# A change to a kernel

A Trainium2 kernel in Tile. Each change is traced through the code before it is run; then its result is given, and at the end why.

## The inputs

From the reference program:

~~~python
D_MODEL = 1024
BATCH = 1
SEQ = 1024
DEPTH = 2
N_MIXERS = 2
CONV_WIDTH = 31
HGRN_HEADS = 8
HGRN_DK = D_MODEL // HGRN_HEADS
HGRN_DV = D_MODEL // HGRN_HEADS
FORGET_DIM = HGRN_HEADS * HGRN_DK
CHUNK = 64
D_FF = 4 * D_MODEL
N_CONV_LAYERS = (DEPTH + 1) // 2
N_HGRN_LAYERS = DEPTH // 2
EPS = 1e-6
kernel_name = "hybrid_conformer_hgrn2_adaln_encoder"
_drawn_inputs = setup_inputs
def setup_inputs(seed: int = 0) -> dict:
    key = jax.random.key(seed)
    ks = jax.random.split(key, 20)
    f32 = jnp.float32
    D = D_MODEL
    def nrm(k, shape, scale):
        return jax.random.normal(k, shape, f32) * scale
    return {
        "x": nrm(ks[0], (BATCH, SEQ, D), 1.0),
        "c": nrm(ks[1], (BATCH, D), 1.0),
        "norm1_g": 1.0 + nrm(ks[2], (DEPTH, D), 0.05),
        "norm2_g": 1.0 + nrm(ks[3], (DEPTH, D), 0.05),
        "ada_w": nrm(ks[4], (DEPTH, D, 6 * D), 0.5 * D ** -0.5),
        "ada_b": nrm(ks[5], (DEPTH, 6 * D), 0.01),
        "mlp_w1": nrm(ks[6], (DEPTH, D, D_FF), D ** -0.5),
        "mlp_w2": nrm(ks[7], (DEPTH, D_FF, D), D_FF ** -0.5),
        "conv_w_in": nrm(ks[8], (N_CONV_LAYERS, D, 2 * D), D ** -0.5),
        "conv_dw_w": nrm(ks[9], (N_CONV_LAYERS, CONV_WIDTH, D), CONV_WIDTH ** -0.5),
        "conv_dw_b": nrm(ks[10], (N_CONV_LAYERS, D), 0.01),
        "conv_ln_g": 1.0 + nrm(ks[11], (N_CONV_LAYERS, D), 0.05),
        "conv_ln_b": nrm(ks[12], (N_CONV_LAYERS, D), 0.01),
        "conv_w_out": nrm(ks[13], (N_CONV_LAYERS, D, D), D ** -0.5),
        "hgrn_w_in": nrm(ks[14], (N_HGRN_LAYERS, D, 5 * D), D ** -0.5),
        "hgrn_lb_logits": nrm(ks[15], (DEPTH, FORGET_DIM), 0.5),
        "hgrn_gn_g": 1.0 + nrm(ks[16], (N_HGRN_LAYERS, D), 0.05),
        "hgrn_w_out": nrm(ks[17], (N_HGRN_LAYERS, D, D), D ** -0.5),
        "final_g": 1.0 + nrm(ks[18], (D,), 0.05),
    }
def setup_inputs(seed=0):
    import zlib
    import numpy as np
    out = dict(_drawn_inputs(seed))
    spreads = {}
    factors = {'norm1_g': 3.638,
     'conv_dw_b': 8.0,
     'conv_ln_g': 4.896,
     'conv_ln_b': 8.0,
     'hgrn_lb_logits': 6.935,
     'hgrn_gn_g': 6.413}
    for name, (base, spread) in spreads.items():
        noise = np.random.default_rng([zlib.crc32(name.encode()), seed]).standard_normal(out[name].shape)
        drawn = base * np.exp(spread * noise) if base else spread * noise
        out[name] = __import__('jax').numpy.asarray(drawn.astype(out[name].dtype))
    for name, factor in factors.items():
        out[name] = (out[name] * factor).astype(out[name].dtype)
    return out
~~~

## The kernel

This version passes the check below. Parts that the changes do not touch are left out, as marked.

~~~python
import concourse.bass as bass
import numpy as np
from concourse import mybir
F32 = mybir.dt.float32
F32R = mybir.dt.float32r
U8 = mybir.dt.uint8
AF = mybir.ActivationFunctionType
ALU = mybir.AluOpType
P = 128
D = 1024
T = 1024
NB = D // P
H = 512
NH = 8
FF = 4 * D
FC = 4
NCHUNK = FF // P // FC
KW = 31
PAD = KW // 2
EPS = 1e-6
C = 128
NC = T // C
LEVELS = [1, 2, 4, 8, 16, 32, 64]
GATES = [[], [], [], [], [], [0], [1], [2], [3, 4, 5, 6, 7]]
TAPS = [(2, 12)] + [(3, 12)] * 5 + [(5, 10)] * 2
_VECS = [("c", 8), ("norm1_g", 16), ("norm2_g", 16), ("conv_dw_b", 8), ("conv_ln_g", 8), ("conv_ln_b", 8),
         ("hgrn_lb_logits", 16), ("hgrn_gn_g", 8), ("final_g", 8)]
VOFF = {}
# ... lines 29 to 32 left out
NVEC = _o
class K:
    def __init__(self, tc, ins, out):
        self.tc, self.nc, self.ins, self.out = tc, tc.nc, ins, out
        self.uid = 0
        self.turn = {"acc": 0, "aux": 0}
        self.pq = None
    def nm(self, s):
        self.uid += 1
        return f"{s}_{self.uid}"
    def t512(self, s="t"):
        return self.tp.tile([P, H], F32, tag="t", name=self.nm(s))
    def bank(self, tag):
        self.turn[tag] = (self.turn[tag] + 1) % 4
        pool = self.pq if self.pq is not None and self.turn[tag] == 3 else self.pp
        return pool.tile([P, H], F32, tag=tag, name=self.nm(tag))
    def acc(self):
        return self.bank("acc")
    def aux(self):
        return self.bank("aux")
    def plan(self):
        i = self.ins
        L = []
# ... lines 56 to 62 left out
        for l in range(2):
            if l == 1:
# ... lines 65 to 71 left out
                for b in range(NB):
                    L.append((("ho", b), col(i["hgrn_w_out"][0], b)))
            w1, w2 = i["mlp_w1"][l], i["mlp_w2"][l]
            def second(ch):
                for q in range(4):
                    L.append((("w2", l, ch, q),
                              w2[ch * FC * P:(ch + 1) * FC * P, q * 256:(q + 1) * 256].rearrange(
                                  "(k p) n -> p k n", p=P)))
            for ob in range(NCHUNK * FC):
                L.append((("w1", l, ob), col(w1, ob)))
                if ob % FC == 0 and ob > 0:
                    second(ob // FC - 1)
            second(NCHUNK - 1)
        self.wlist = L
        self.extra = {(k, b) for k in ("co", "ho") for b in range(3, NB)} | {("w2", l, NCHUNK - 1, 3) for l in range(2)}
        self.wnext = 0
        self.wready = {}
    def prep(self, upto):
        nc = self.nc
        while self.wnext <= min(upto, len(self.wlist) - 1):
            key, ap = self.wlist[self.wnext]
            raw = self.wp.tile([P, 1024], F32, tag="raw", name=self.nm("raw"), bufs=2)
            n = ap.shape[-1]
            nc.sync.dma_start(out=raw.rearrange("p (k n) -> p k n", n=n), in_=ap)
            x = key in self.extra
            wh, wl = ((self.sp if x else self.wp).tile([P, 1024], F32R, tag="a" if x else t, name=self.nm(t))
                      for t in ("wh", "wl"))
            nc.scalar.copy(out=wh, in_=raw)
            nc.vector.tensor_tensor(out=wl, in0=raw, in1=wh.bitcast(F32), op=ALU.subtract)
            self.wready[key] = (wh.rearrange("p (k n) -> p k n", n=n), wl.rearrange("p (k n) -> p k n", n=n))
            self.wnext += 1
    def weights(self, key, ahead=2):
        i = next(j for j, (k, _) in enumerate(self.wlist) if k == key)
        if ahead:
            self.prep(i + ahead)
        return self.wready[key]
    def mm3(self, ps, w, cols, acts):
        wh, wl = w
        n = len(acts)
        for k in range(n):
            hi, lo = acts[k][:, 0], acts[k][:, 1]
            self.nc.tensor.matmul(ps, wh[:, k, cols], hi, start=(k == 0), stop=False)
            self.nc.tensor.matmul(ps, wh[:, k, cols], lo, start=False, stop=False)
            self.nc.tensor.matmul(ps, wl[:, k, cols], hi, start=False, stop=(k == n - 1))
    def split(self, dst, src):
        self.nc.scalar.copy(out=dst[:, 0], in_=src)
        self.nc.vector.tensor_tensor(out=dst[:, 1], in0=src, in1=dst[:, 0].bitcast(F32), op=ALU.subtract)
    def setup(self):
        nc, cp = self.nc, self.cp
        self.ident = cp.tile([P, P], F32, name="ident")
        nc.sync.dma_start(out=self.ident, in_=self.ins["ident"])
        vt = self.t512("vt")
        nc.sync.dma_start(out=vt[0:NVEC, 0:256], in_=self.ins["vecs"])
        self.ones_d = cp.tile([P, P], F32, name="ones_d")
        nc.vector.memset(self.ones_d, 1.0 / D)
        self.ones_c = cp.tile([P, 1], F32, name="ones_c")
        nc.vector.memset(self.ones_c, 1.0)
        self.ones_m = cp.tile([P, P], F32, name="ones_m")
        nc.vector.memset(self.ones_m, 1.0)
        self.ones_h = cp.tile([P, 1], F32, name="ones_h")
        nc.vector.memset(self.ones_h, 1.0 / P)
        self.masks = cp.tile([P, len(LEVELS), P], U8, name="masks")
        self.mod = cp.tile([P, 2, 6, NB], F32, name="mod")
        self.AB = cp.tile([P, 2, 2, NB], F32, name="AB")
        ps = self.aux()
        nc.tensor.transpose(ps[:, 0:NVEC], vt[0:NVEC, 0:P], self.ident[0:NVEC, 0:NVEC])
        nc.tensor.transpose(ps[:, 128:224], vt[0:96, 128:256], self.ident[0:96, 0:96])
        self.vec = cp.tile([P, NVEC], F32, name="vec")
        nc.vector.tensor_copy(out=self.vec, in_=ps[:, 0:NVEC])
        self.adab = cp.tile([P, 96], F32, name="adab")
        nc.vector.tensor_copy(out=self.adab, in_=ps[:, 128:224])
        self.cond = cp.tile([P, NB], F32, name="cond")
        cc = self.V("c")
        nc.scalar.activation(out=self.cond, in_=cc, func=AF.Sigmoid)
        nc.vector.tensor_tensor(out=self.cond, in0=cc, in1=self.cond, op=ALU.mult)
    def V(self, name, layer=0):
        o = VOFF[name] + layer * NB
        return self.vec[:, o:o + NB]
    def setup_late(self):
        nc, cp = self.nc, self.cp
        st = self.sp.tile([P, T], F32, tag="mst", name="mst", bufs=1)
        nc.sync.dma_start(out=st[:, 0:len(LEVELS) * P], in_=self.ins["masks"])
        nc.vector.tensor_copy(out=self.masks.rearrange("p l t -> p (l t)"), in_=st[:, 0:len(LEVELS) * P])
        st = self.sp.tile([P, T], F32, tag="dwst", name="dwst", bufs=1)
        nc.sync.dma_start(out=st[0:KW, :], in_=self.ins["conv_dw_w"][0])
        ps = self.aux()
        for b in range(NB):
            nc.tensor.transpose(ps[:, b * KW:(b + 1) * KW], st[0:KW, b * P:(b + 1) * P], self.ident[0:KW, 0:KW])
        self.dw = cp.tile([P, NB, KW], F32, name="dw")
        nc.vector.tensor_copy(out=self.dw.rearrange("p b k -> p (b k)"), in_=ps[:, 0:NB * KW])
    def lower_bounds(self):
        nc, cp = self.nc, self.cp
        l0, l1 = self.V("hgrn_lb_logits", 0), self.V("hgrn_lb_logits", 1)
        w = cp.tile([P, 5, NB], F32, name="lbw")
        e = w[:, 0:2]
        nc.vector.tensor_tensor(out=w[:, 2], in0=l0, in1=l1, op=ALU.max)
        nc.vector.tensor_tensor(out=w[:, 0], in0=l0, in1=w[:, 2], op=ALU.subtract)
        nc.vector.tensor_tensor(out=w[:, 1], in0=l1, in1=w[:, 2], op=ALU.subtract)
        nc.scalar.activation(out=e, in_=e, func=AF.Exp)
        nc.vector.tensor_tensor(out=w[:, 2], in0=w[:, 0], in1=w[:, 1], op=ALU.add)
        nc.vector.reciprocal(out=w[:, 2], in_=w[:, 2])
        nc.vector.tensor_tensor(out=w[:, 0], in0=w[:, 0], in1=w[:, 2], op=ALU.mult)
        nc.vector.tensor_tensor(out=w[:, 1], in0=w[:, 1], in1=w[:, 2], op=ALU.mult)
        nc.vector.tensor_tensor(out=w[:, 1], in0=w[:, 0], in1=w[:, 1], op=ALU.add)
        nc.vector.tensor_tensor(out=w[:, 3], in0=w[:, 1], in1=w[:, 0], op=ALU.subtract)
        nc.vector.tensor_scalar(out=w[:, 4], in0=w[:, 3], scalar1=-1.0, scalar2=1.0, op0=ALU.mult, op1=ALU.add)
        self.lb, self.lbc = w[:, 3], w[:, 4]
    def ada(self, layer, part, bufs=1):
        nc, sp = self.nc, self.sp
        w = self.ins["ada_w"][layer].rearrange("(k p) n -> p k n", p=P)
        acc = sp.tile([P, D], F32, tag="adacc", name=self.nm("adacc"), bufs=1)
        for k in range(NB):
            raw = sp.tile([P, D], F32, tag="aw", name=self.nm("aw"), bufs=bufs)
            nc.sync.dma_start(out=raw, in_=w[:, k, part * D:(part + 1) * D])
            if k == 0:
                nc.vector.tensor_scalar(out=acc, in0=raw, scalar1=self.cond[:, 0:1], scalar2=None, op0=ALU.mult)
            else:
                nc.vector.scalar_tensor_tensor(out=acc, in0=raw, scalar=self.cond[:, k:k + 1], in1=acc,
                                               op0=ALU.mult, op1=ALU.add)
            if k < NB - 1:
                yield
        ps = self.aux()
        for b in range(NB):
            nc.tensor.matmul(ps[:, b:b + 1], acc[:, b * P:(b + 1) * P], self.ones_c, start=True, stop=True)
        o = (layer * 6 + part) * NB
        nc.vector.tensor_tensor(out=self.mod[:, layer, part], in0=ps[:, 0:NB], in1=self.adab[:, o:o + NB], op=ALU.add)
        if part in (1, 4):
            n = 0 if part == 1 else 1
            g = self.V("norm1_g" if part == 1 else "norm2_g", layer)
            nc.vector.scalar_tensor_tensor(out=self.AB[:, layer, n], in0=self.mod[:, layer, part], scalar=1.0, in1=g,
                                           op0=ALU.add, op1=ALU.mult)
        yield
    def adas(self, items, bufs=1):
        for layer, part in items:
            yield from self.ada(layer, part, bufs)
    def gcol(self, layer, part, b):
        return self.mod[:, layer, part, b:b + 1]
    def newton_rsqrt(self, r, v, q):
        nc = self.nc
        nc.scalar.activation(out=r, in_=v, func=AF.Sqrt)
        nc.vector.reciprocal(out=r, in_=r)
        nc.vector.tensor_tensor(out=q, in0=r, in1=r, op=ALU.mult)
        nc.vector.scalar_tensor_tensor(out=q, in0=v, scalar=-0.5, in1=q, op0=ALU.mult, op1=ALU.mult)
        nc.vector.scalar_tensor_tensor(out=r, in0=q, scalar=1.5, in1=r, op0=ALU.add, op1=ALU.mult)
    def rms(self, sqs):
        nc = self.nc
        ps = self.aux()
        n = len(sqs)
        for j in range(4):
            for i, sq in enumerate(sqs):
                nc.tensor.matmul(ps[:, j:j + 1], sq[:, j * P:(j + 1) * P], self.ones_d[:, 0:1],
                                 start=(i == 0), stop=(i == n - 1))
        w = self.rp.tile([P, 3, 4], F32, tag="r", name=self.nm("rw"))
        v, r, q = w[:, 0], w[:, 1], w[:, 2]
        nc.vector.tensor_scalar(out=v, in0=ps[:, 0:4], scalar1=EPS, scalar2=None, op0=ALU.add)
        self.newton_rsqrt(r, v, q)
        d = self.t512("d")
        out = self.aux()
        for j in range(4):
            c = slice(j * P, (j + 1) * P)
            nc.vector.tensor_scalar(out=d[:, c], in0=self.ident, scalar1=r[:, j:j + 1], scalar2=None, op0=ALU.mult)
            nc.tensor.matmul(out[:, c], self.ones_m, d[:, c], start=True, stop=True)
        return out
    def sumsq(self, srcs, eng=None):
        nc = self.nc
        eng = eng or nc.vector
        a = None
        for b, s in enumerate(srcs):
            sq = self.t512("sq")
            nc.scalar.activation(out=sq, in_=s, func=AF.Square)
            if a is None:
                a = sq
            else:
                eng.tensor_tensor(out=a, in0=a, in1=sq, op=ALU.add)
        return a
    def hs(self, s):
        return slice(s * H, (s + 1) * H)
    def xnorm(self, s, eng=None):
        return self.rms([self.sumsq([self.x[b][:, self.hs(s)] for b in range(NB)], eng)])
    def norm_mod(self, layer, n, s, r=None):
        nc = self.nc
        if r is None:
            r = self.xnorm(s)
        res = []
        for b in range(NB):
            t = self.t512("h")
            shift = self.gcol(layer, 3 * n, b)
            nc.vector.scalar_tensor_tensor(out=t, in0=self.x[b][:, self.hs(s)], scalar=self.AB[:, layer, n, b:b + 1],
                                           in1=r, op0=ALU.mult, op1=ALU.mult)
            h = self.hp.tile([P, 2, H], F32R, tag="h", name=self.nm("h"))
            nc.scalar.activation(out=h[:, 0], in_=t, func=AF.Identity, bias=shift)
            nc.vector.scalar_tensor_tensor(out=h[:, 1], in0=t, scalar=shift, in1=h[:, 0].bitcast(F32),
                                           op0=ALU.add, op1=ALU.subtract)
            res.append(h)
        return res
    def load_x(self, s):
        nc = self.nc
        toks = []
        for j in range(4):
            xt = self.sp.tile([P, D], F32, tag="xt", name=self.nm("xt"))
            nc.sync.dma_start(out=xt, in_=self.ins["x"][s * H + j * P:s * H + (j + 1) * P, :])
            toks.append(xt)
        for b in range(NB):
            ps = self.acc()
            for j in range(4):
                nc.tensor.transpose(ps[:, j * P:(j + 1) * P], toks[j][:, b * P:(b + 1) * P], self.ident)
            nc.scalar.copy(out=self.x[b][:, self.hs(s)], in_=ps)
    def residual(self, ps, layer, part, b, s):
        x = self.x[b][:, self.hs(s)]
        self.nc.vector.scalar_tensor_tensor(out=x, in0=ps, scalar=self.gcol(layer, part, b), in1=x,
                                            op0=ALU.mult, op1=ALU.add)
    def conv_in(self, b, h):
        nc, sp = self.nc, self.sp
        u = sp.tile([P, T + 2 * PAD], F32, tag="u", name=self.nm("u"), bufs=3)
        nc.gpsimd.memset(u[:, 0:PAD], 0.0)
        nc.gpsimd.memset(u[:, PAD + T:], 0.0)
        ws = [self.weights(("ci", b, i)) for i in range(2)]
        for s in range(2):
            pa, pg = self.acc(), self.acc()
            self.mm3(pa, ws[0], slice(0, P), h[s])
            self.mm3(pg, ws[1], slice(0, P), h[s])
            sg = self.t512("sg")
            nc.scalar.activation(out=sg, in_=pg, func=AF.Sigmoid)
            nc.vector.tensor_tensor(out=u[:, PAD + s * H:PAD + (s + 1) * H], in0=pa, in1=sg, op=ALU.mult)
            yield u
    def conv_pe(self, b, u):
        nc, sp = self.nc, self.sp
        dw, n = self.dw[:, b], TAPS[b][0]
        dg = []
        for tap in range(n):
            d = sp.tile([P, P], F32, tag="dg", name=self.nm("dg"), bufs=4)
            nc.scalar.activation(out=d, in_=self.ident, func=AF.Copy, scale=dw[:, tap:tap + 1])
            dg.append(d)
        ac = [self.aux() for _ in range(2)]
        for s in range(2):
            for tap in range(n):
                nc.tensor.matmul(ac[s], dg[tap], u[:, s * H + tap:s * H + tap + H], start=(tap == 0),
                                 stop=(tap == n - 1))
        return ac
    def conv_taps(self, b, s, u, ac, mu):
        nc, sp = self.nc, self.sp
        dw = self.dw[:, b]
        n0, n1 = TAPS[b]
        us = lambda tap: u[:, s * H + tap:s * H + tap + H]
        y = sp.tile([P, H], F32, tag="y", name=self.nm("y"), bufs=2 * NB)
        for tap in range(n0, n0 + n1):
            if tap == n0:
                nc.scalar.activation(out=y, in_=us(tap), func=AF.Identity, scale=dw[:, tap:tap + 1],
                                     bias=self.V("conv_dw_b")[:, b:b + 1])
            else:
                p = sp.tile([P, H], F32, tag="p", name=self.nm("p"), bufs=2)
                nc.scalar.activation(out=p, in_=us(tap), func=AF.Copy, scale=dw[:, tap:tap + 1])
                nc.gpsimd.tensor_tensor(out=y, in0=y, in1=p, op=ALU.add)
        for tap in range(n0 + n1, KW):
            nc.vector.scalar_tensor_tensor(out=ac, in0=us(tap), scalar=dw[:, tap:tap + 1], in1=ac,
                                           op0=ALU.mult, op1=ALU.add)
        nc.vector.tensor_tensor(out=y, in0=ac, in1=y, op=ALU.add)
        nc.tensor.matmul(mu, self.ones_d, y, start=(b == 0), stop=(b == NB - 1))
        return y
    def conv_norm(self, ys, mu):
        nc = self.nc
        for b in range(NB):
            nc.vector.tensor_tensor(out=ys[b], in0=ys[b], in1=mu, op=ALU.subtract)
        r = self.rms([self.sumsq(ys)])
        z = []
        for b in range(NB):
            g, be = self.V("conv_ln_g")[:, b:b + 1], self.V("conv_ln_b")[:, b:b + 1]
            nc.vector.scalar_tensor_tensor(out=ys[b], in0=ys[b], scalar=g, in1=r, op0=ALU.mult, op1=ALU.mult)
            t = self.t512("sg")
            nc.scalar.activation(out=t, in_=ys[b], func=AF.Sigmoid, bias=be)
            nc.vector.scalar_tensor_tensor(out=t, in0=ys[b], scalar=be, in1=t, op0=ALU.add, op1=ALU.mult)
            hh = self.hp.tile([P, 2, H], F32R, tag="h", name=self.nm("z"))
            self.split(hh, t)
            z.append(hh)
        return z
    def conv_layer(self, h):
        nc = self.nc
        mus = [self.mu.tile([P, H], F32, tag="mu", name=self.nm("mu")) for _ in range(2)]
        gen = self.adas([(0, 2)])
        Y = [[], []]
        u = list(self.conv_in(0, h))[0]
        for b in range(NB):
            nxt = self.conv_in(b + 1, h) if b + 1 < NB else iter(())
            un = next(nxt, None)
            ac = self.conv_pe(b, u)
            next(nxt, None)
            for s in range(2):
                Y[s].append(self.conv_taps(b, s, u, ac[s], mus[s]))
            next(gen, None)
            u = un
        return [self.conv_norm(Y[s], mus[s]) for s in range(2)]
    def out_proj(self, key, z, layer, mid=None, step=lambda: None):
        for s in range(2):
            for b in range(NB):
                w = self.weights((key, b), 3 if s == 0 else 0)
                ps = self.acc()
                self.mm3(ps, w, slice(0, P), z[s])
                self.residual(ps, layer, 2, b, s)
                step()
            if mid and s == 0:
                mid()
    def mlp(self, layer, h, mid=None, step=lambda: None):
        nc = self.nc
        ring = {}
        def first(ob):
            w = self.weights(("w1", layer, ob))
            for s in range(2):
                ps = self.acc()
                self.mm3(ps, w, slice(0, P), h[s])
                r = self.t512("r")
                nc.scalar.activation(out=r, in_=ps, func=AF.Relu)
                a = self.sp.tile([P, 2, H], F32R, tag="a", name=self.nm("a"))
                nc.scalar.activation(out=a[:, 0], in_=r, func=AF.Square)
                nc.vector.scalar_tensor_tensor(out=r, in0=ps, scalar=0.0, in1=r, op0=ALU.max, op1=ALU.mult)
                nc.vector.tensor_tensor(out=a[:, 1], in0=r, in1=a[:, 0].bitcast(F32), op=ALU.subtract)
                ring[ob, s] = a
            step()
        def group(ch, q, s, ahead=2):
            w = self.weights(("w2", layer, ch, q), ahead)
            acts = [ring[ch * FC + k, s] for k in range(FC)]
            for m in range(2):
                ps = self.acc()
                self.mm3(ps, w, slice(m * P, (m + 1) * P), acts)
                self.residual(ps, layer, 5, 2 * q + m, s)
        for ob in range(NCHUNK * FC):
            first(ob)
            if ob % FC == 0 and ob > 0:
                for q in range(4):
                    for s in range(2):
                        group(ob // FC - 1, q, s)
                    step()
        for s in range(2):
            for q in range(4):
                group(NCHUNK - 1, q, s, 3)
            if mid and s == 0:
                mid()
    def hgrn_in(self, hd, h, out):
        nc = self.nc
        sp = self.sp
        col = slice(hd, hd + 1)
        def proj(part):
            w = self.weights(("hi", hd, part))
            r = []
            for s in range(2):
                ps = self.acc()
                self.mm3(ps, w, slice(0, P), h[s])
                r.append(ps)
            return r
        F = [sp.tile([P, T], F32, tag="e4", name=self.nm("F"), bufs=3) for _ in range(2)]
        KK = [sp.tile([P, T], F32, tag="k4", name=self.nm("K"), bufs=5) for _ in range(2)]
        for d, part in ((0, 1), (1, 2)):
# ... lines 423 to 435 left out
        QQ = sp.tile([P, 2, T], F32, tag="q8", name=self.nm("QQ"), bufs=1)
        q = sp.tile([P, T], F32, tag="e4", name=self.nm("q"), bufs=3)
# ... lines 438 to 454 left out
        V = sp.tile([P, NC, P], F32, tag="v4", name=self.nm("V"), bufs=2)
# ... lines 456 to 460 left out
        out.update(F=F, KK=KK, QQ=QQ, q=q, ks=ks, V=V)
        yield
    @staticmethod
    def view(t, off, dims):
        a = t[:]
        return bass.AP(a.tensor, a.offset + off, [list(a.ap[0])] + [list(x) for x in dims])
    def scan(self, hd, e):
        nc, sp = self.nc, self.sp
        F, KK, QQ, q, ks, V = (e[n] for n in ("F", "KK", "QQ", "q", "ks", "V"))
        ST = sp.tile([P, T], F32, tag="s4", name=self.nm("ST"))
# ... lines 471 to 478 left out
        A, B = KK
        dec = [(F[0], 0), (F[1], 0)]
        for li, c in enumerate(LEVELS):
# ... lines 482 to 497 left out
            N = sp.tile([P, T], F32, tag="k4", name=self.nm("K"), bufs=5)
# ... lines 499 to 510 left out
            A = N
            if li == 0:
                nt, noff = sp.tile([P, T], F32, tag="s4", name=self.nm("T2")), 0
# ... lines 514 to 529 left out
        TC = lambda d, n: self.view(dec[d][0], dec[d][1] + n, [[1, 1]])
        Sb = sp.tile([P, NC, P], F32, tag="s4", name=self.nm("Sb"))
        Sf = self.t512("Sf").rearrange("p (n v) -> p n v", v=P)
        def states(d, grp):
            lo = min(grp)
            S = (Sf, Sb)[d]
# ... lines 536 to 583 left out
    def head_norm(self, h0, h1):
        nc = self.nc
        n = h1 - h0
        w = self.sp.tile([P, 2, NH * NC], F32, tag="hw", name=self.nm("hw"), bufs=1)
# ... lines 588 to 590 left out
        for hd in range(h0, h1):
            for s in range(2):
                ps = self.aux()
                for j in range(4):
                    k = (hd - h0) * NC + 4 * s + j
                    d = self.sp.tile([P, P], F32, tag="d", name=self.nm("d"), bufs=3)
# ... lines 597 to 601 left out
    def gate(self, hd, h):
        nc = self.nc
        w = self.weights(("hi", hd, 4))
        for s in range(2):
            ps = self.acc()
            self.mm3(ps, w, slice(0, P), h[s])
            g = self.t512("g")
            nc.scalar.activation(out=g, in_=ps, func=AF.Sigmoid)
            nc.vector.scalar_tensor_tensor(out=g, in0=ps, scalar=self.V("hgrn_gn_g")[:, hd:hd + 1], in1=g,
                                           op0=ALU.mult, op1=ALU.mult)
            m = self.M[hd][:, self.hs(s)]
            nc.vector.tensor_tensor(out=m, in0=m, in1=g, op=ALU.mult)
    def hgrn_layer(self, h):
        nc = self.nc
        self.var = self.sp.tile([P, NH, NC], F32, tag="var", name="var", bufs=1)
        self.M = []
        prev = None
        for hd in range(NH + 1):
            e = {}
            if hd < NH:
                self.M.append(self.xp.tile([P, T], F32, tag="x", name=self.nm("m")))
            gsc = self.scan(hd - 1, prev) if prev is not None else iter(())
            def steps():
                if hd < NH:
                    yield from self.hgrn_in(hd, h, e)
                for g in GATES[hd]:
                    if g < NH - 1:
                        self.gate(g, h)
                        yield
# ... lines 631 to 638 left out
        for _ in nrm:
            pass
        for _ in self.head_norm(NH - 1, NH):
# ... lines 642 to 644 left out
        for s in range(2):
            for b in range(NB):
                hh = self.hp.tile([P, 2, H], F32R, tag="h", name=self.nm("z"))
# ... lines 648 to 650 left out
    def finish(self):
        nc = self.nc
        for s in range(2):
# ... lines 654 to 658 left out
            for j in range(4):
                o = self.sp.tile([P, D], F32, tag="o", name=self.nm("o"), bufs=4)
# ... lines 661 to 671 left out
    def build(self):
        tc, nc = self.tc, self.nc
        self.plan()
        with tc.tile_pool(name="cp", bufs=1) as self.cp, tc.tile_pool(name="xp", bufs=NB) as self.xp, \
                tc.tile_pool(name="hp", bufs=2 * NB) as self.hp, tc.tile_pool(name="wp", bufs=3) as self.wp, \
                tc.tile_pool(name="tp", bufs=7) as self.tp, tc.tile_pool(name="rp", bufs=4) as self.rp, \
                tc.tile_pool(name="dp", bufs=1, space=bass.MemoryType.DRAM) as self.dp:
            self.x = [self.xp.tile([P, T], F32, tag="x", name=self.nm("x")) for _ in range(NB)]
            with tc.tile_pool(name="pp", bufs=3, space=bass.MemoryType.PSUM) as self.pp:
                with tc.tile_pool(name="mu", bufs=2, space=bass.MemoryType.PSUM) as self.mu:
                    with tc.tile_pool(name="start", bufs=4) as self.sp:
                        self.setup()
                        self.load_x(0)
                        gen = self.adas([(0, 1), (0, 0)], 6)
                        for _ in range(6):
                            next(gen)
                        r = self.xnorm(0, nc.gpsimd)
                        for _ in gen:
                            pass
                        self.load_x(1)
                        h = [self.norm_mod(0, 0, 0, r)]
                        h.append(self.norm_mod(0, 0, 1, self.xnorm(1, nc.gpsimd)))
                        self.setup_late()
                    with tc.tile_pool(name="conv", bufs=NB) as self.sp:
                        z = self.conv_layer(h)
                with tc.tile_pool(name="pq", bufs=1, space=bass.MemoryType.PSUM) as self.pq:
                    self.rest(z)
    def rest(self, z):
        tc, nc = self.tc, self.nc
        with tc.tile_pool(name="mlp0", bufs=10) as self.sp:
            self.lower_bounds()
            h, h2 = [], []
            gen = self.adas([(0, 4), (0, 3), (0, 5), (1, 1), (1, 0), (1, 2), (1, 4), (1, 3), (1, 5)], 2)
            def twice():
                next(gen, None)
                next(gen, None)
            self.out_proj("co", z, 0, mid=lambda: h.append(self.norm_mod(0, 1, 0)), step=twice)
            h.append(self.norm_mod(0, 1, 1))
            self.mlp(0, h, mid=lambda: h2.append(self.norm_mod(1, 0, 0)), step=lambda: next(gen, None))
            h2.append(self.norm_mod(1, 0, 1))
            assert next(gen, None) is None
        spill = [self.dp.tile([P, T], F32, name=f"spill{b}") for b in range(NB)]
        for b in range(NB):
            nc.sync.dma_start(out=spill[b], in_=self.x[b])
        with tc.tile_pool(name="hgrn", bufs=2) as self.sp:
            z = self.hgrn_layer(h2)
        self.x = [self.xp.tile([P, T], F32, tag="x", name=self.nm("x")) for _ in range(NB)]
        for b in range(NB):
            nc.sync.dma_start(out=self.x[b], in_=spill[b])
        with tc.tile_pool(name="mlp1", bufs=10) as self.sp:
            h = []
            self.out_proj("ho", z, 1, mid=lambda: h.append(self.norm_mod(1, 1, 0)))
            h.append(self.norm_mod(1, 1, 1))
            self.mlp(1, h)
        with tc.tile_pool(name="fin", bufs=4) as self.sp:
            self.finish()
_INS = ["x", "ada_w", "mlp_w1", "mlp_w2", "conv_w_in", "conv_dw_w", "conv_w_out", "hgrn_w_in", "hgrn_w_out"]
def _consts():
    s, t = np.arange(P)[:, None], np.arange(P)[None, :]
    x = s ^ t
    masks = np.concatenate([((x >= c) & (x < 2 * c)).astype(np.float32) for c in LEVELS], axis=1)
    return {"ident": np.eye(P, dtype=np.float32), "masks": np.ascontiguousarray(masks)}
def _arrays(inputs):
    a = {n: np.ascontiguousarray(inputs[n]) for n in _INS}
    a["x"] = a["x"].reshape(T, D)
    vecs = np.concatenate([np.asarray(inputs[n]).reshape(-1, P) for n, _ in _VECS])
    a["vecs"] = np.ascontiguousarray(np.concatenate([vecs, np.asarray(inputs["ada_b"]).reshape(-1, P)], axis=1))
    a.update(_consts())
    return a
def kernel(**inputs):
# ... lines 742 to 746 left out
    aps = {n: nc.dram_tensor(f"in_{n}", a.shape, mybir.dt.from_np(a.dtype), kind="ExternalInput").ap()
           for n, a in arrays.items()}
    out = nc.dram_tensor("out", (T, D), F32, kind="ExternalOutput").ap()
# ... lines 750 to 754 left out
~~~

## The check

Each version is built for the chip and then run in the instruction-level simulator with its race detector on. The run must end, and the outputs must be finite and agree with the reference within bounds. A version can fail by a data race, a semaphore race, a deadlock, NaN or inf, wrong values, a read of memory that it has not written, or a refusal by the build. The simulator fills memory that was never written with NaN and refuses most reads of bytes that still belong to an earlier tile. Tile gives a tile its slot at its first write; tiles of one tag take their slots in the order in which the code first writes them, while other ready work may be reordered; a deadlock over slots is found when the kernel is built.

## Change 1, to the kernel above

~~~diff
--- before.py
+++ after.py
@@ -22,7 +22,7 @@
 NC = T // C
 LEVELS = [1, 2, 4, 8, 16, 32, 64]
 GATES = [[], [], [], [], [], [0], [1], [2], [3, 4, 5, 6, 7]]
-TAPS = [(2, 12)] + [(3, 12)] * 5 + [(5, 10)] * 2
+TAPS = [(3, 12)] * 6 + [(6, 9), (10, 8)]
 _VECS = [("c", 8), ("norm1_g", 16), ("norm2_g", 16), ("conv_dw_b", 8), ("conv_ln_g", 8), ("conv_ln_b", 8),
          ("hgrn_lb_logits", 16), ("hgrn_gn_g", 8), ("final_g", 8)]
 VOFF = {}
@@ -83,7 +83,9 @@
                     second(ob // FC - 1)
             second(NCHUNK - 1)
         self.wlist = L
-        self.extra = {(k, b) for k in ("co", "ho") for b in range(3, NB)} | {("w2", l, NCHUNK - 1, 3) for l in range(2)}
+        self.extra = {("ho", b): ("sp", "a", 1) for b in range(3, NB)}
+        self.extra.update({("w2", l, NCHUNK - 1, 3): ("sp", "a", 1) for l in range(2)})
+        self.extra.update({("co", b): ("sp", "a", 1) if b < 6 else ("yp", "y", 2) for b in range(3, NB)})
         self.wnext = 0
         self.wready = {}
     def prep(self, upto):
@@ -93,12 +95,16 @@
             raw = self.wp.tile([P, 1024], F32, tag="raw", name=self.nm("raw"), bufs=2)
             n = ap.shape[-1]
             nc.sync.dma_start(out=raw.rearrange("p (k n) -> p k n", n=n), in_=ap)
-            x = key in self.extra
-            wh, wl = ((self.sp if x else self.wp).tile([P, 1024], F32R, tag="a" if x else t, name=self.nm(t))
-                      for t in ("wh", "wl"))
-            nc.scalar.copy(out=wh, in_=raw)
-            nc.vector.tensor_tensor(out=wl, in0=raw, in1=wh.bitcast(F32), op=ALU.subtract)
-            self.wready[key] = (wh.rearrange("p (k n) -> p k n", n=n), wl.rearrange("p (k n) -> p k n", n=n))
+            pool, tag, m = self.extra.get(key, ("wp", None, 1))
+            pool = getattr(self, pool)
+            parts = []
+            for i in range(m):
+                c = slice(i * 1024 // m, (i + 1) * 1024 // m)
+                wh, wl = (pool.tile([P, 1024 // m], F32R, tag=tag or t, name=self.nm(t)) for t in ("wh", "wl"))
+                nc.scalar.copy(out=wh, in_=raw[:, c])
+                nc.vector.tensor_tensor(out=wl, in0=raw[:, c], in1=wh.bitcast(F32), op=ALU.subtract)
+                parts += [(wh[:, k * n:(k + 1) * n], wl[:, k * n:(k + 1) * n]) for k in range(1024 // m // n)]
+            self.wready[key] = parts
             self.wnext += 1
     def weights(self, key, ahead=2):
         i = next(j for j, (k, _) in enumerate(self.wlist) if k == key)
@@ -106,16 +112,16 @@
             self.prep(i + ahead)
         return self.wready[key]
     def mm3(self, ps, w, cols, acts):
-        wh, wl = w
         n = len(acts)
         for k in range(n):
             hi, lo = acts[k][:, 0], acts[k][:, 1]
-            self.nc.tensor.matmul(ps, wh[:, k, cols], hi, start=(k == 0), stop=False)
-            self.nc.tensor.matmul(ps, wh[:, k, cols], lo, start=False, stop=False)
-            self.nc.tensor.matmul(ps, wl[:, k, cols], hi, start=False, stop=(k == n - 1))
-    def split(self, dst, src):
+            wh, wl = (t[:, cols] for t in w[k])
+            self.nc.tensor.matmul(ps, wh, hi, start=(k == 0), stop=False)
+            self.nc.tensor.matmul(ps, wh, lo, start=False, stop=False)
+            self.nc.tensor.matmul(ps, wl, hi, start=False, stop=(k == n - 1))
+    def split(self, dst, src, eng=None):
         self.nc.scalar.copy(out=dst[:, 0], in_=src)
-        self.nc.vector.tensor_tensor(out=dst[:, 1], in0=src, in1=dst[:, 0].bitcast(F32), op=ALU.subtract)
+        (eng or self.nc.vector).tensor_tensor(out=dst[:, 1], in0=src, in1=dst[:, 0].bitcast(F32), op=ALU.subtract)
     def setup(self):
         nc, cp = self.nc, self.cp
         self.ident = cp.tile([P, P], F32, name="ident")
@@ -176,23 +182,47 @@
         nc.vector.tensor_tensor(out=w[:, 3], in0=w[:, 1], in1=w[:, 0], op=ALU.subtract)
         nc.vector.tensor_scalar(out=w[:, 4], in0=w[:, 3], scalar1=-1.0, scalar2=1.0, op0=ALU.mult, op1=ALU.add)
         self.lb, self.lbc = w[:, 3], w[:, 4]
-    def ada(self, layer, part, bufs=1):
-        nc, sp = self.nc, self.sp
+    def ada(self, layer, part, bufs=None):
+        nc = self.nc
         w = self.ins["ada_w"][layer].rearrange("(k p) n -> p k n", p=P)
-        acc = sp.tile([P, D], F32, tag="adacc", name=self.nm("adacc"), bufs=1)
+        acc = [self.t512("adacc") for _ in range(2)]
         for k in range(NB):
-            raw = sp.tile([P, D], F32, tag="aw", name=self.nm("aw"), bufs=bufs)
+            if bufs:
+                raw = self.sp.tile([P, D], F32, tag="aw", name=self.nm("aw"), bufs=bufs)
+            else:
+                raw = self.hp.tile([P, D], F32, tag="h", name=self.nm("raw"))
             nc.sync.dma_start(out=raw, in_=w[:, k, part * D:(part + 1) * D])
-            if k == 0:
-                nc.vector.tensor_scalar(out=acc, in0=raw, scalar1=self.cond[:, 0:1], scalar2=None, op0=ALU.mult)
-            else:
-                nc.vector.scalar_tensor_tensor(out=acc, in0=raw, scalar=self.cond[:, k:k + 1], in1=acc,
-                                               op0=ALU.mult, op1=ALU.add)
+            for j in range(2):
+                if k == 0:
+                    nc.vector.tensor_scalar(out=acc[j], in0=raw[:, self.hs(j)], scalar1=self.cond[:, 0:1], scalar2=None,
+                                            op0=ALU.mult)
+                else:
+                    nc.vector.scalar_tensor_tensor(out=acc[j], in0=raw[:, self.hs(j)], scalar=self.cond[:, k:k + 1],
+                                                   in1=acc[j], op0=ALU.mult, op1=ALU.add)
             if k < NB - 1:
                 yield
+        self.ada_done(layer, part, [acc[b // 4][:, b % 4 * P:(b % 4 + 1) * P] for b in range(NB)], self.ones_c)
+        yield
+    def ada_pe(self, layer, part):
+        nc = self.nc
+        w = self.ins["ada_w"][layer].rearrange("(k p) n -> p k n", p=P)
+        ps = [self.acc() for _ in range(2)]
+        for k in range(NB):
+            raw = self.hp.tile([P, D], F32, tag="h", name=self.nm("raw"))
+            nc.sync.dma_start(out=raw, in_=w[:, k, part * D:(part + 1) * D])
+            for j in range(2):
+                nc.tensor.matmul(ps[j][0:1], self.cond[:, k:k + 1], raw[:, self.hs(j)], start=(k == 0), stop=(k == NB - 1))
+        rows = []
+        for j in range(2):
+            row = self.sp.tile([P, H], F32, tag="p", name=self.nm("row"), bufs=2)[0:1]
+            nc.scalar.copy(out=row, in_=ps[j][0:1])
+            rows += [row[:, i * P:(i + 1) * P] for i in range(4)]
+        self.ada_done(layer, part, rows, self.ones_c[0:1])
+    def ada_done(self, layer, part, rows, one):
+        nc = self.nc
         ps = self.aux()
         for b in range(NB):
-            nc.tensor.matmul(ps[:, b:b + 1], acc[:, b * P:(b + 1) * P], self.ones_c, start=True, stop=True)
+            nc.tensor.matmul(ps[:, b:b + 1], rows[b], one, start=True, stop=True)
         o = (layer * 6 + part) * NB
         nc.vector.tensor_tensor(out=self.mod[:, layer, part], in0=ps[:, 0:NB], in1=self.adab[:, o:o + NB], op=ALU.add)
         if part in (1, 4):
@@ -200,8 +230,7 @@
             g = self.V("norm1_g" if part == 1 else "norm2_g", layer)
             nc.vector.scalar_tensor_tensor(out=self.AB[:, layer, n], in0=self.mod[:, layer, part], scalar=1.0, in1=g,
                                            op0=ALU.add, op1=ALU.mult)
-        yield
-    def adas(self, items, bufs=1):
+    def adas(self, items, bufs=None):
         for layer, part in items:
             yield from self.ada(layer, part, bufs)
     def gcol(self, layer, part, b):
@@ -217,10 +246,10 @@
         nc = self.nc
         ps = self.aux()
         n = len(sqs)
-        for j in range(4):
-            for i, sq in enumerate(sqs):
+        for i, sq in enumerate(sqs):
+            for j in range(4):
                 nc.tensor.matmul(ps[:, j:j + 1], sq[:, j * P:(j + 1) * P], self.ones_d[:, 0:1],
-                                 start=(i == 0), stop=(i == n - 1))
+                                 start=(i == 0 and j == 0), stop=(i == n - 1 and j == 3))
         w = self.rp.tile([P, 3, 4], F32, tag="r", name=self.nm("rw"))
         v, r, q = w[:, 0], w[:, 1], w[:, 2]
         nc.vector.tensor_scalar(out=v, in0=ps[:, 0:4], scalar1=EPS, scalar2=None, op0=ALU.add)
@@ -232,22 +261,23 @@
             nc.vector.tensor_scalar(out=d[:, c], in0=self.ident, scalar1=r[:, j:j + 1], scalar2=None, op0=ALU.mult)
             nc.tensor.matmul(out[:, c], self.ones_m, d[:, c], start=True, stop=True)
         return out
-    def sumsq(self, srcs, eng=None):
-        nc = self.nc
-        eng = eng or nc.vector
+    def sumsq(self, srcs, pe=False):
+        nc = self.nc
+        sqs = []
         a = None
         for b, s in enumerate(srcs):
             sq = self.t512("sq")
             nc.scalar.activation(out=sq, in_=s, func=AF.Square)
-            if a is None:
+            if pe or a is None:
                 a = sq
+                sqs.append(sq)
             else:
-                eng.tensor_tensor(out=a, in0=a, in1=sq, op=ALU.add)
-        return a
+                nc.vector.tensor_tensor(out=a, in0=a, in1=sq, op=ALU.add)
+        return sqs
     def hs(self, s):
         return slice(s * H, (s + 1) * H)
-    def xnorm(self, s, eng=None):
-        return self.rms([self.sumsq([self.x[b][:, self.hs(s)] for b in range(NB)], eng)])
+    def xnorm(self, s, pe=False):
+        return self.rms(self.sumsq([self.x[b][:, self.hs(s)] for b in range(NB)], pe))
     def norm_mod(self, layer, n, s, r=None):
         nc = self.nc
         if r is None:
@@ -282,7 +312,7 @@
                                             op0=ALU.mult, op1=ALU.add)
     def conv_in(self, b, h):
         nc, sp = self.nc, self.sp
-        u = sp.tile([P, T + 2 * PAD], F32, tag="u", name=self.nm("u"), bufs=3)
+        u = sp.tile([P, T + 2 * PAD], F32, tag="u", name=self.nm("u"))
         nc.gpsimd.memset(u[:, 0:PAD], 0.0)
         nc.gpsimd.memset(u[:, PAD + T:], 0.0)
         ws = [self.weights(("ci", b, i)) for i in range(2)]
@@ -297,23 +327,19 @@
     def conv_pe(self, b, u):
         nc, sp = self.nc, self.sp
         dw, n = self.dw[:, b], TAPS[b][0]
-        dg = []
+        ac = [self.aux() for _ in range(2)]
         for tap in range(n):
             d = sp.tile([P, P], F32, tag="dg", name=self.nm("dg"), bufs=4)
             nc.scalar.activation(out=d, in_=self.ident, func=AF.Copy, scale=dw[:, tap:tap + 1])
-            dg.append(d)
-        ac = [self.aux() for _ in range(2)]
-        for s in range(2):
-            for tap in range(n):
-                nc.tensor.matmul(ac[s], dg[tap], u[:, s * H + tap:s * H + tap + H], start=(tap == 0),
-                                 stop=(tap == n - 1))
+            for s in range(2):
+                nc.tensor.matmul(ac[s], d, u[:, s * H + tap:s * H + tap + H], start=(tap == 0), stop=(tap == n - 1))
         return ac
     def conv_taps(self, b, s, u, ac, mu):
         nc, sp = self.nc, self.sp
         dw = self.dw[:, b]
         n0, n1 = TAPS[b]
         us = lambda tap: u[:, s * H + tap:s * H + tap + H]
-        y = sp.tile([P, H], F32, tag="y", name=self.nm("y"), bufs=2 * NB)
+        y = self.yp.tile([P, H], F32, tag="y", name=self.nm("y"))
         for tap in range(n0, n0 + n1):
             if tap == n0:
                 nc.scalar.activation(out=y, in_=us(tap), func=AF.Identity, scale=dw[:, tap:tap + 1],
@@ -322,17 +348,32 @@
                 p = sp.tile([P, H], F32, tag="p", name=self.nm("p"), bufs=2)
                 nc.scalar.activation(out=p, in_=us(tap), func=AF.Copy, scale=dw[:, tap:tap + 1])
                 nc.gpsimd.tensor_tensor(out=y, in0=y, in1=p, op=ALU.add)
+        av = ac
         for tap in range(n0 + n1, KW):
-            nc.vector.scalar_tensor_tensor(out=ac, in0=us(tap), scalar=dw[:, tap:tap + 1], in1=ac,
-                                           op0=ALU.mult, op1=ALU.add)
-        nc.vector.tensor_tensor(out=y, in0=ac, in1=y, op=ALU.add)
+            if tap == n0 + n1 and n0 > 4:
+                av = self.acc()
+                nc.vector.tensor_scalar(out=av, in0=us(tap), scalar1=dw[:, tap:tap + 1], scalar2=None, op0=ALU.mult)
+            else:
+                nc.vector.scalar_tensor_tensor(out=av, in0=us(tap), scalar=dw[:, tap:tap + 1], in1=av,
+                                               op0=ALU.mult, op1=ALU.add)
+        nc.vector.tensor_tensor(out=y, in0=av, in1=y, op=ALU.add)
+        if av is not ac:
+            nc.vector.tensor_tensor(out=y, in0=ac, in1=y, op=ALU.add)
         nc.tensor.matmul(mu, self.ones_d, y, start=(b == 0), stop=(b == NB - 1))
         return y
-    def conv_norm(self, ys, mu):
-        nc = self.nc
-        for b in range(NB):
-            nc.vector.tensor_tensor(out=ys[b], in0=ys[b], in1=mu, op=ALU.subtract)
-        r = self.rms([self.sumsq(ys)])
+    def conv_center(self, ys, mu, s):
+        nc = self.nc
+        if s:
+            m = self.t512("mu")
+            nc.scalar.copy(out=m, in_=mu)
+        for y in ys:
+            if s:
+                nc.gpsimd.tensor_tensor(out=y, in0=y, in1=m, op=ALU.subtract)
+            else:
+                nc.vector.tensor_tensor(out=y, in0=y, in1=mu, op=ALU.subtract)
+        return self.rms(self.sumsq(ys))
+    def conv_swish(self, ys, r):
+        nc = self.nc
         z = []
         for b in range(NB):
             g, be = self.V("conv_ln_g")[:, b:b + 1], self.V("conv_ln_b")[:, b:b + 1]
@@ -341,35 +382,41 @@
             nc.scalar.activation(out=t, in_=ys[b], func=AF.Sigmoid, bias=be)
             nc.vector.scalar_tensor_tensor(out=t, in0=ys[b], scalar=be, in1=t, op0=ALU.add, op1=ALU.mult)
             hh = self.hp.tile([P, 2, H], F32R, tag="h", name=self.nm("z"))
-            self.split(hh, t)
+            self.split(hh, t, nc.gpsimd)
             z.append(hh)
         return z
     def conv_layer(self, h):
-        nc = self.nc
-        mus = [self.mu.tile([P, H], F32, tag="mu", name=self.nm("mu")) for _ in range(2)]
-        gen = self.adas([(0, 2)])
-        Y = [[], []]
-        u = list(self.conv_in(0, h))[0]
-        for b in range(NB):
-            nxt = self.conv_in(b + 1, h) if b + 1 < NB else iter(())
-            un = next(nxt, None)
-            ac = self.conv_pe(b, u)
-            next(nxt, None)
-            for s in range(2):
-                Y[s].append(self.conv_taps(b, s, u, ac[s], mus[s]))
-            next(gen, None)
-            u = un
-        return [self.conv_norm(Y[s], mus[s]) for s in range(2)]
-    def out_proj(self, key, z, layer, mid=None, step=lambda: None):
-        for s in range(2):
-            for b in range(NB):
-                w = self.weights((key, b), 3 if s == 0 else 0)
-                ps = self.acc()
-                self.mm3(ps, w, slice(0, P), z[s])
-                self.residual(ps, layer, 2, b, s)
-                step()
-            if mid and s == 0:
-                mid()
+        nc, tc = self.nc, self.tc
+        with tc.tile_pool(name="y", bufs=2 * NB) as self.yp:
+            mus = [self.mu.tile([P, H], F32, tag="mu", name=self.nm("mu")) for _ in range(2)]
+            Y = [[], []]
+            with tc.tile_pool(name="conv", bufs=3) as self.sp:
+                u = list(self.conv_in(0, h))[0]
+                for b in range(NB):
+                    nxt = self.conv_in(b + 1, h) if b + 1 < NB else iter(())
+                    un = next(nxt, None)
+                    ac = self.conv_pe(b, u)
+                    next(nxt, None)
+                    for s in range(2):
+                        Y[s].append(self.conv_taps(b, s, u, ac[s], mus[s]))
+                    u = un
+                r = self.conv_center(Y[0], mus[0], 0)
+                self.ada_pe(0, 2)
+                self.ada_pe(0, 4)
+            with tc.tile_pool(name="convout", bufs=6) as self.sp:
+                z = [self.conv_swish(Y[0], r)]
+                r = self.conv_center(Y[1], mus[1], 1)
+                gen = self.adas([(0, 3)])
+                self.out_proj("co", z, 0, 0, step=lambda: next(gen, None))
+                z.append(self.conv_swish(Y[1], r))
+        return z
+    def out_proj(self, key, z, layer, s, step=lambda: None):
+        for b in range(NB):
+            w = self.weights((key, b), 3 if s == 0 else 0)
+            ps = self.acc()
+            self.mm3(ps, w, slice(0, P), z[s])
+            self.residual(ps, layer, 2, b, s)
+            step()
     def mlp(self, layer, h, mid=None, step=lambda: None):
         nc = self.nc
         ring = {}
@@ -685,15 +732,14 @@
                         gen = self.adas([(0, 1), (0, 0)], 6)
                         for _ in range(6):
                             next(gen)
-                        r = self.xnorm(0, nc.gpsimd)
+                        r = self.xnorm(0, True)
                         for _ in gen:
                             pass
                         self.load_x(1)
                         h = [self.norm_mod(0, 0, 0, r)]
-                        h.append(self.norm_mod(0, 0, 1, self.xnorm(1, nc.gpsimd)))
+                        h.append(self.norm_mod(0, 0, 1, self.xnorm(1)))
                         self.setup_late()
-                    with tc.tile_pool(name="conv", bufs=NB) as self.sp:
-                        z = self.conv_layer(h)
+                    z = self.conv_layer(h)
                 with tc.tile_pool(name="pq", bufs=1, space=bass.MemoryType.PSUM) as self.pq:
                     self.rest(z)
     def rest(self, z):
@@ -701,11 +747,9 @@
         with tc.tile_pool(name="mlp0", bufs=10) as self.sp:
             self.lower_bounds()
             h, h2 = [], []
-            gen = self.adas([(0, 4), (0, 3), (0, 5), (1, 1), (1, 0), (1, 2), (1, 4), (1, 3), (1, 5)], 2)
-            def twice():
-                next(gen, None)
-                next(gen, None)
-            self.out_proj("co", z, 0, mid=lambda: h.append(self.norm_mod(0, 1, 0)), step=twice)
+            gen = self.adas([(0, 5), (1, 1), (1, 0), (1, 2), (1, 4), (1, 3), (1, 5)], 2)
+            h.append(self.norm_mod(0, 1, 0))
+            self.out_proj("co", z, 0, 1)
             h.append(self.norm_mod(0, 1, 1))
             self.mlp(0, h, mid=lambda: h2.append(self.norm_mod(1, 0, 0)), step=lambda: next(gen, None))
             h2.append(self.norm_mod(1, 0, 1))
@@ -720,7 +764,9 @@
             nc.sync.dma_start(out=self.x[b], in_=spill[b])
         with tc.tile_pool(name="mlp1", bufs=10) as self.sp:
             h = []
-            self.out_proj("ho", z, 1, mid=lambda: h.append(self.norm_mod(1, 1, 0)))
+            self.out_proj("ho", z, 1, 0)
+            h.append(self.norm_mod(1, 1, 0))
+            self.out_proj("ho", z, 1, 1)
             h.append(self.norm_mod(1, 1, 1))
             self.mlp(1, h)
         with tc.tile_pool(name="fin", bufs=4) as self.sp:
~~~

### Trace

1. The diff, in order.
 - `TAPS`: PE/Pool/DVE tap split per block.
 - `plan`: `extra` becomes key → (pool, tag, pieces), with `co` 6 and 7 in `yp`, tag `y`.
 - `prep`/`mm3`/`split`: weights become a list of (wh, wl) per k; `split` takes an engine.
 - `ada`: two `t` accumulators, raw from `hp` or `aw`. New `ada_pe` and `ada_done`.
 - `rms`: i is the outer loop, with one start per bank. `sumsq`/`xnorm`: `pe` flag.
 - `conv_in`, `conv_pe`, `conv_taps`: pool defaults, `yp`, an extra `acc` bank.
 - `conv_norm` is split into `conv_center` and `conv_swish`. `conv_layer` opens pools `y`, `conv`, `convout`.
 - `out_proj`: one s per call. `build`, `rest`: callers, and a shorter `gen` list.

2. TAPS. The sums n0+n1 are 15, 15 and 18, so the DVE takes 16, 16 and 13 taps; the table has 6+2 = 8 entries for NB = 8. In `conv_taps` with n0 = 6 or 10, `av` is written whole by `tensor_scalar` before any accumulation, then both `av` and `ac` are added to `y`. Each DVE instruction has at most one PSUM tensor input. Closed.

3. prep. For n = 128, m = 1: 1024//1//128 = 8 parts. For n = 256: 4 parts. For m = 2: two pieces of 512 columns, 4 parts each, in order 0..7. `mm3` reads `w[k]` for k below 8 or 4. Indices agree. Lines 456 to 460 of `hgrn_in` are left out, so any direct unpacking there cannot be judged.

4. rms. Is a missing start on j = 1..3 harmful? The Trainium skill's PSUM page states that `first_mm` clears the bits of the whole 2 KiB bank on the quadrants written, and that a matmul without it overwrites where the bit is clear. The call with i = 0, j = 0 writes all 128 partitions, so columns 1..3 are overwritten at i = 0 and accumulate afterwards. Closed, for one source or eight.

5. Eight `sq` tiles in seven `t` slots. `xnorm(0, True)` runs while `ada(0,1)` holds two accumulators, leaving five slots. Does sq5 wait for ever? With i outermost, sq0 is read only by its four matmuls, which need sq0 and the `ps` bank alone. They are ready work and can precede sq5, freeing a slot. The accumulators are freed by k = 6 and 7, which need only DMAs and DVE work. No cycle follows.

6. ada_pe. `cond[:, k:k+1]` (K=128, M=1) against raw [128, 512] gives one row in `ps[j][0:1]`. ScalarE copies it to partition 0 of a `p` tile. Then row [1,128] against `ones_c[0:1]` gives [128,1]. All fp32, with legal shapes. `cond` and `ones_c` are written in `setup`. Raw uses `hp` slots, free once `conv_in(7)` has read `h`. Two accumulator banks of the three `acc` slots are held, which suffices.

7. GpSimd operands. `conv_center` with s = 1 uses `m`, an SBUF copy of `mu`; s = 0 uses VectorE on PSUM. `split` on GpSimd reads `t` and `dst`, both SBUF. No GpSimd instruction meets PSUM.

8. Space. The y pool takes 16 × 2 KiB = 32 KiB, `conv` now keeps three `u` tiles plus small tags, and `convout` takes 6 × 4 KiB for tag `a`. The removed `adacc` and `aw` of the conv phase outweigh nothing here that grows; no overflow appears.

9. Pool lifetimes. `co` 3..5 are placed in `convout` and `co` 6, 7 in `y`, at `out_proj(..., s=0)`. Yet `self.out_proj("co", z, 0, 1)` runs in `rest`, after both `with` blocks have closed, and reads `self.wready` of those tiles. Can something overwrite them first? `mlp0` tiles may take those bytes; their first writes in program order come in `mlp`, after these matmuls. Whether Tile permits an access after the pool closes is not stated, so this stays a possible fault. `co` 0..2 sit in `wp`, which stays open.

10. Modulation parts, writer against first reader.
 - Part 2: `ada_pe(0, 2)` precedes `out_proj`. Written.
 - Part 4: `ada_pe(0, 4)` writes `AB[:, 0, 1]`. Written.
 - Part 3: the `gen` of `adas([(0, 3)])` gets eight `step` calls. Each `ada` yields seven times for k = 0..6; the eighth `next` does k = 7 and `ada_done`. Written before `norm_mod(0, 1, 0)`.
 - Part 5: the new list starts with (0, 5). Before, `twice` in `out_proj` gave 32 `next` calls, which finished four parts, (0, 5) among them. Now `self.out_proj("co", z, 0, 1)` has no step, so `mlp` begins with zero calls made.

11. Counting inside `mlp(0)`. `first(0)` to `first(4)` each call `step()`: five `next` calls, so k = 0..4 are done. At ob = 4, `ob % FC == 0 and ob > 0` holds, and `group(0, 0, 0)` calls `residual(ps, 0, 5, 0, 0)`, which reads `gcol(0, 5, 0)` = `mod[:, 0, 5, 0:1]`. `ada_done(0, 5)` runs only at call eight. Calls made by each q:
 - q = 0: 5, read before the write, blocks 0 and 1.
 - q = 1: 6, blocks 2 and 3, likewise.
 - q = 2: 7, blocks 4 and 5, likewise.
 - q = 3: 8, blocks 6 and 7, written by then.
 
12. Could another write fill `mod[:, 0, 5]` sooner? The only writer is the `tensor_tensor` in `ada_done`, and there is no memset of `mod`. `mod` is in `cp`, opened first with bufs=1, and its other parts are already written. Tile keeps the program's read-before-write order, so reordering cannot help. The bytes are unwritten on every schedule, and as a scalar they reach `x` for blocks 0 to 5.

13. End count: 32 + 28 = 60 calls against 56 yields, so the `assert` holds and does not stop the build.

14. Ranking. The read of `mod[:, 0, 5]` before `ada_done(0, 5)` is certain on every schedule. The use of `co` weights after their pools close is earlier but only possible. The expected outcome is a read of memory never written, with NaN in `x` as its consequence if the read itself is not reported.

Verdict before the run: it reads memory that it has not written, or goes out of bounds (chance of passing: 4 in 100).

### Result

The version read memory that it had not written, or went out of bounds.

~~~text
RuntimeError: Attempt to read data for sbuf tensor mod_105 (id: 21) accessed memory that's uninitialized
~~~

## Trying a fix

Step 11 found it: `mod_105` is the `mod` tile, and `residual` reads part 5 of layer 0 before the eighth `next(gen)`. The repair must supply eight calls before `mlp(0)`; placing them after `out_proj("co", z, 0, 1)` writes `aw` only after the last `co` matmuls.

~~~diff
--- before.py
+++ after.py
@@ -751,4 +751,6 @@
             h.append(self.norm_mod(0, 1, 0))
             self.out_proj("co", z, 0, 1)
+            for _ in range(NB):
+                next(gen)
             h.append(self.norm_mod(0, 1, 1))
             self.mlp(0, h, mid=lambda: h2.append(self.norm_mod(1, 0, 0)), step=lambda: next(gen, None))
~~~

Eight calls run k = 0..7 and `ada_done(0, 5)`, so `mod[:, 0, 5]` is written before `group(0, 0, 0)`. The other six parts need 48 of the 60 calls in `mlp`, and the `assert` still holds. No accumulators stay held across `norm_mod(0, 1, 1)`, and no tile size changes. The remaining risk is a later fault hidden by this one, in the left-out lines or in bytes reused from `y` and `convout`; it looks small. Chance of passing: 85 in 100.

The patched version passed the check.

The run confirms that eight calls before `mlp(0)` cure the fault; it does not show the bytes `aw` took, and the patched version was not run on a chip. "Must supply eight calls before `mlp(0)`" is too strict: `first(0)` to `first(4)` make five calls before the first `group`, so three calls before `mlp(0)` would be enough. Given up is the spreading of (0, 5) over the steps of `mlp`. Two calls in each early `step` is another place.

## Why change 1 failed

The cause is borne out by the code and the message: `ada_done` is the only printed writer of these bytes, `setup` sets nothing in `mod`, and the simulator refuses the read.

Before the change, `twice` protected these lines: its calls in `out_proj` finished four parts of the old list, (0, 5) among them, before `mlp(0)`. A chip's output could be wrong (inferred, not run): whatever bytes lay there would scale the first chunk's output into `x` for blocks 0 to 5.

The trace in hindsight. The trace's forecast was right. Steps 10 and 11 decided it: 32 earlier calls against none, then five before the first `group`; the counts 5, 6, 7, 8 recount correctly.

Step 5 is incomplete in "freed by k = 6 and 7, which need only DMAs and DVE work": the last readers of the two accumulators are the eight matmuls of `ada_done`, which need TensorE and an `aux` bank. The patched version has the same lines and passed, so no deadlock follows.

Step 12 is false in "its other parts are already written": at that moment only layer 0's parts 0 to 4 are; all six of layer 1 are unwritten.

Step 13's 60 and 56 are right, but the `assert` follows from neither: every `yield` gives None, so it cannot fail. The same holds for "the `assert` still holds" in the try's forecast.

Step 9 left a doubt over `co` weights read after their pools close. The patched version still reads them there, so the check accepts it. Step 3 left the left-out lines of `hgrn_in` open and step 8 formed no total; the patched version has the same lines and allocations there, and passed.

To carry over. When a change shortens or moves a generator that writes values piecemeal, or drops calls that drive it, count the `next` calls made before each first read. An `assert next(gen, None) is None` on a generator with bare yields does not show that the generator has ended.
